# A change to a kernel

A Trainium2 kernel in Tile for eight cores. Each change is traced through the code before it is run; then its result is given, and at the end why.

## The inputs

From the reference program:

~~~python
D_MODEL = 2048
BATCH = 1
SEQ = 256
DEPTH = 2
POOL_WIDTH = D_MODEL // 2
POOL_WINDOWS = (2, 4, 8, 16)
POOL_GROUP = POOL_WIDTH // len(POOL_WINDOWS)
HEAD_DIM = 128
N_HEADS = (D_MODEL - POOL_WIDTH) // HEAD_DIM
N_KV = 2
GROUP_SIZE = N_HEADS // N_KV
ATT_WIDTH = N_HEADS * HEAD_DIM
KV_WIDTH = N_KV * HEAD_DIM
CMP_LEN = 32
CMP_STRIDE = 16
SLC_LEN = 64
SLC_TOPK = 16
WIN = 512
Q_BLOCK = 128
SLC_Q_CHUNK = 32
D_FF = -(-8 * D_MODEL // (3 * 256)) * 256
IN_COLS = POOL_WIDTH + ATT_WIDTH + 6 * KV_WIDTH + 3 * N_HEADS
NORM_EPS = 1e-6
NEG_INF = -1e30
FORCE_BONUS = 1e3
kernel_name = "hymba_pool_nsa_alibi_adaln_block"
_drawn_inputs = setup_float32
def setup_float32(seed: int = 0) -> dict:
    key = jax.random.key(0)
    ks = jax.random.split(key, 17)
    f32 = jnp.float32
    nrm = lambda k, shape, s: jax.random.normal(k, shape, f32) * s
    L = DEPTH
    return {
        "x": nrm(ks[0], (BATCH, SEQ, D_MODEL), 1.0),
        "c": nrm(ks[1], (BATCH, D_MODEL), 1.0),
        "w_ada": nrm(ks[2], (L, D_MODEL, 6 * D_MODEL), 0.5 * D_MODEL ** -0.5),
        "b_ada": nrm(ks[3], (L, 6 * D_MODEL), 0.02),
        "norm_g": 1.0 + nrm(ks[4], (L, 2, D_MODEL), 0.05),
        "w_in": nrm(ks[5], (L, D_MODEL, IN_COLS), D_MODEL ** -0.5),
        "q_gain": 1.0 + nrm(ks[6], (L, HEAD_DIM), 0.05),
        "k_gain": 1.0 + nrm(ks[7], (L, 3, HEAD_DIM), 0.05),
        "pe_cmp": nrm(ks[8], (L, 2, CMP_LEN, HEAD_DIM), 0.5),
        "w_cmp1": nrm(ks[9], (L, 2, CMP_LEN * HEAD_DIM, HEAD_DIM), (CMP_LEN * HEAD_DIM) ** -0.5),
        "w_cmp2": nrm(ks[10], (L, 2, HEAD_DIM, HEAD_DIM), HEAD_DIM ** -0.5),
        "w_pool": nrm(ks[11], (L, len(POOL_WINDOWS), POOL_GROUP, POOL_GROUP), POOL_GROUP ** -0.5),
        "pool_scale": 1.0 + nrm(ks[12], (L, POOL_WIDTH), 0.05),
        "w_out": nrm(ks[13], (L, D_MODEL, D_MODEL), D_MODEL ** -0.5),
        "w_gate_up": nrm(ks[14], (L, D_MODEL, 2 * D_FF), D_MODEL ** -0.5),
        "w_down": nrm(ks[15], (L, D_FF, D_MODEL), D_FF ** -0.5),
    }
def setup_float32(seed=0):
    import zlib
    import numpy as np
    out = dict(_drawn_inputs(seed))
    spreads = {}
    factors = {'q_gain': 8.0, 'k_gain': 8.0, 'pool_scale': 4.175}
    for name, (base, spread) in spreads.items():
        noise = np.random.default_rng([zlib.crc32(name.encode()), seed]).standard_normal(out[name].shape)
        drawn = base * np.exp(spread * noise) if base else spread * noise
        out[name] = __import__('jax').numpy.asarray(drawn.astype(out[name].dtype))
    for name, factor in factors.items():
        out[name] = (out[name] * factor).astype(out[name].dtype)
    return out
def setup_inputs():
    return {k: jnp.asarray(v).astype(jnp.bfloat16) for k, v in setup_float32(0).items()}
~~~

## The kernel

This version passes the check below. Parts that the changes do not touch are left out, as marked.

~~~python
import numpy as np
import ml_dtypes
import concourse.bass as bass
from concourse import mybir
ALL = ("core_a", "core_b", "hbm")
AF = mybir.ActivationFunctionType
OP = mybir.AluOpType
AX = mybir.AxisListType
BF = mybir.dt.bfloat16
F32 = mybir.dt.float32
GROUPS = [list(range(8))]
T, D, L = 256, 2048, 2
# ... lines 13 to 15 left out
BLOCKS = [[0], [1]]
# ... lines 17 to 28 left out
def _tables():
# ... lines 30 to 47 left out
    cols = np.zeros((8, 128, 16), np.float32)
# ... lines 49 to 61 left out
    return alibi.astype(ml_dtypes.bfloat16), pool.astype(ml_dtypes.bfloat16), cols
def kernel(tc, ins, outs):
# ... lines 64 to 68 left out
    cols_d = nc.inline_tensor(cols_np, name="cols_tab")
    ident_d = nc.inline_tensor(np.eye(128, dtype=np.float32), name="ident_tab")
    identb_d = nc.inline_tensor(np.eye(128, dtype=ml_dtypes.bfloat16), name="identb_tab")
    SYNC = mybir.DependencyInfo(mybir.DependencyClass.Sync, mybir.DependencyReason.DATA)
    stream = []
    def wdma(out_ap, in_ap, cost=1.0):
        d = nc.sync.dma_start(out=out_ap, in_=in_ap)
        n = 2 * cost
        for e in out_ap.shape:
            n *= e
        after = 0
        for prev, pn in reversed(stream):
            if after + n > WINDOW_BYTES:
                tc.add_manual_dep(d.ins, prev.ins.name, SYNC, reason="weight stream window")
                break
            after += pn
        stream.append((d, n))
        return d
    pid = nc.sync.partition_id()
    rr = pid % 4
    gg = pid // 4
    vpid = nc.vector.partition_id()
    cst = tc.sbuf_pool(name="cst", bufs=1)
    wp = tc.sbuf_pool(name="wp", bufs=1)
    ap_ = tc.sbuf_pool(name="act", bufs=1)
    ps_acc = tc.psum_pool(name="ps_acc", bufs=4)
    ps_sm = tc.psum_pool(name="ps_sm", bufs=4)
    with cst as cst, wp as wp, ap_ as act, ps_acc as ps_acc, ps_sm as ps_sm:
        def acc(shape, dt=F32):
            return ps_acc.tile(shape, dt, name="acc", tag="acc")
# ... lines 99 to 124 stand in the diff
        def load_ada(l, j):
            t = wp.tile([128, 16, 256], BF, name=f"ada{j}", tag=f"ada{j % 3}")
            src = ins["w_ada"][l, :, bass.ds(pid * 256 + j * 2048, 256)].rearrange("(k p) n -> p k n", p=128)
# ... lines 128 to 158 stand in the diff
            wdma(wo[:, 0:8], src[:, 0:8])
            wdma(wo[:, 8:16], src[:, 8:16])
            W[l]["o"] = wo
        def load_gu(l):
            ts = []
            for k4 in range(4):
                t = wp.tile([128, 4, 2, 768], BF, name=f"w_gu{k4}")
                for k in range(4):
                    kk = k4 * 4 + k
                    s = ins["w_gate_up"][l, kk * 128 : (kk + 1) * 128, :].rearrange("p (s c n) -> p s c n", s=2, c=8)
                    wdma(t[:, k, :, 0:FF], s[:, :, bass.ds(pid, 1), :].rearrange("p s c n -> p s (c n)"))
                ts.append(t)
# ... lines 171 to 178 stand in the diff
                src = ins["w_down"][l, 0:640, q * 512 : q * 512 + 512].rearrange("(k p) n -> p k n", p=128)
                wdma(t[:, 0:3], src[:, 0:3])
# ... lines 181 to 188 stand in the diff
                for i in range(L):
                    wdma(
                        pe_raw[32 * i : 32 * i + 32, :],
                        ins["pe_cmp"][i, 0].rearrange("l (h d) -> l h d", h=2)[:, bass.ds(rr % 2, 1), :].rearrange("l h d -> l (h d)"),
# ... lines 193 to 203 stand in the diff
            load_ada(l, 4)
            load_gu(l)
            load_ada(l, 5)
            load_down(l)
        vps = small([128, 58], BF)
        nc.tensor.transpose(vps[:], vr[:], identb[0:58, 0:58])
        vc = cst.tile([128, 58], F32, name="vc")
        nc.vector.tensor_copy(vc[:], vps[:])
        th = cst.tile([128, 16], F32, name="cth")
        nc.scalar.activation(th[:], vc[:, 0:16], AF.Tanh, scale=0.5)
        cs = cst.tile([128, 16], F32, name="cs")
        nc.vector.scalar_tensor_tensor(out=cs[:], in0=th[:], scalar=1.0, in1=vc[:, 0:16], op0=OP.add, op1=OP.mult)
        cond = cst.tile([128, 16], BF, name="cond")
        nc.vector.tensor_scalar(out=cond[:], in0=cs[:], scalar1=0.5, scalar2=None, op0=OP.mult)
        qg = cst.tile([128, 2], F32, name="qg")
        nc.vector.tensor_scalar(out=qg[:], in0=vc[:, 48:50], scalar1=128.0**-0.5, scalar2=None, op0=OP.mult)
        mg = cst.tile([128, 2], F32, name="mg")
        for l in range(L):
            k = 50 + 3 * l
            nc.vector.tensor_scalar(out=mg[:, l : l + 1], in0=vc[:, k + 1 : k + 2], scalar1=cols[:, 1:2], scalar2=cols[:, 3:4], op0=OP.mult, op1=OP.add)
# ... lines 224 to 233 stand in the diff
                nc.tensor.transpose(xps[:, ft, tt * 128 : tt * 128 + 128], xa[:, tt, ft * 128 : ft * 128 + 128], identb[:])
        X = []
        for b, blk in enumerate(BLOCKS):
            n = 128 * len(blk)
            xt = act.tile([128, 2, n], F32, name=f"x{b}_0")
            nc.vector.tensor_copy(xt[:], xps[:, :, blk[0] * 128 : blk[0] * 128 + n])
            X.append(xt)
        MOD = [dict() for _ in range(L)]
        def ada(l, j):
            w = W[l]["ada", j]
            p = small([128, 2])
            for ft in range(2):
                for k in range(16):
                    nc.tensor.matmul(p[:, ft : ft + 1], lhsT=w[:, k, ft * 128 : ft * 128 + 128], rhs=cond[:, k : k + 1], start=k == 0, stop=k == 15)
            m = cst.tile([128, 2], F32, name=f"mod{l}_{j}")
            c0 = 16 + 12 * l + 2 * j
            nc.vector.tensor_tensor(out=m[:], in0=p[:], in1=vc[:, c0 : c0 + 2], op=OP.add)
            if j in (1, 4):
                g0 = 40 + 4 * l + (0 if j == 1 else 2)
                nc.vector.scalar_tensor_tensor(out=m[:], in0=m[:], scalar=1.0, in1=vc[:, g0 : g0 + 2], op0=OP.add, op1=OP.mult)
            if j == 5:
                nc.vector.tensor_scalar(out=m[:], in0=m[:], scalar1=0.5, scalar2=None, op0=OP.mult)
            MOD[l][j] = m
# ... lines 257 to 267 left out
        def rsq(p, m, scale, expo, nm):
            n = p.shape[0]
            t = act.tile([n, m], F32, name=f"{nm}_ms")
# ... lines 271 to 274 left out
        def bcast(r, blk_n, nm, psum=None):
# ... lines 276 to 279 left out
        def norm_send(l, b, which):
            nb = len(BLOCKS[b])
            n = 128 * nb
            xt = X[b]
            w = 2 * (n + 1)
            wt = w + 2 * nb
            snd = act.tile([128, wt], BF, name=f"snd{b}")
            sv = snd[:, 0:w].rearrange("p (f n) -> p f n", f=2)
            gp, sh = MOD[l][1 if which == 0 else 4], MOD[l][0 if which == 0 else 3]
            sq = act.tile([128, 2, n], BF, name=f"xsq{b}")
            nc.scalar.activation(sq[:], xt[:], AF.Square)
            p = small([128, nb])
            for i in range(nb):
                for ft in range(2):
                    nc.tensor.matmul(p[:, i : i + 1], lhsT=sq[:, ft, i * 128 : i * 128 + 128], rhs=ones[:], start=ft == 0, stop=ft == 1)
            for ft in range(2):
                nc.vector.tensor_scalar(out=sv[:, ft, 0:n], in0=xt[:, ft, :], scalar1=gp[:, ft : ft + 1], scalar2=None, op0=OP.mult)
            nc.vector.tensor_copy(sv[:, :, n : n + 1], sh[:].rearrange("p (f o) -> p f o", o=1))
            nc.vector.tensor_copy(snd[:, w:wt].bitcast(F32), p[:])
            rcv = act.tile([128, 8, wt], BF, name=f"rcv{which}_{b}", tag=f"rcv_{b}")
            gather(rcv[:], snd[:])
            R[b] = rcv
        def rstd(b, which):
            nb = len(BLOCKS[b])
            n = 128 * nb
            rcv = R[b]
            w = 2 * (n + 1)
            ss = act.tile([128, nb], F32, name=f"ss{b}")
            nc.vector.tensor_reduce(out=ss[:], in_=rcv[:, :, w : w + 2 * nb].bitcast(F32).rearrange("p r t -> p t r"), axis=AX.X, op=OP.add)
            r = rsq(ss[:], nb, 1.0 / D, cols[:, 6 : 6 + nb], f"x{b}")
            yield
            bp = bcast(r, nb, "x")
            bc = act.tile([128, n], F32, name=f"rbc{which}_{b}", tag=f"rbc_{b}")
            nc.scalar.copy(bc[:], bp[:])
# ... lines 314 to 317 left out
        def proj_mm(b, lhs, m):
            n = 128 * len(BLOCKS[b])
# ... lines 320 to 323 left out
        def proj_ev(b, p, m, nm):
            n = 128 * len(BLOCKS[b])
            bias = act.tile([128, 1], F32, name=f"{nm}_b{b}")
            nc.vector.tensor_copy(bias[0:m], p[0:m, n : n + 1])
            t = act.tile([128, n], F32, name=f"{nm}_t{b}", tag=f"{dict(u0='hg', u1='mn').get(nm, nm)}_t{b}")
            nc.vector.tensor_tensor(out=t[0:m], in0=p[0:m, 0:n], in1=BC[b][0:m, :], op=OP.mult)
            return t, bias
        def headnorm(t, bias, b, gain, expo, dst, nm):
            nb = len(BLOCKS[b])
# ... lines 333 to 338 stand in the diff
            r = rsq(p[:], nb, 1.0 / 128, expo, f"{nm}{b}")
            m = act.tile([128, n], F32, name=f"{nm}_m{b}", tag=f"hn_m{b}")
            nc.vector.tensor_scalar(out=m[:], in0=t[:], scalar1=bias[:], scalar2=None, op0=OP.add)
            yield
# ... lines 343 to 348 stand in the diff
            t = act.tile([128, 1], F32, name="hidpe")
            nc.vector.tensor_copy(t[:], p[:])
            KV[l]["hidpe"] = t
        KV = [dict() for _ in range(L)]
        R, BC = {}, {}
        def dims(b):
            n = 128 * len(BLOCKS[b])
            if len(BLOCKS) == 1:
                return n, 0, 15
            return (n, 0, 7) if b == 0 else (n, 7, 15)
        def kv_stage(l, b):
            n, jl, jh = dims(b)
            nb = n // 128
            t0 = BLOCKS[b][0] * 128
            nj = jh - jl
            kvw = n + 32
            kch = KV[l]["kch"]
            snd = act.tile([128, kvw], BF, name=f"kvs{b}")
            if 2 * nj < 32:
                nc.gpsimd.memset(snd[:, n + 2 * nj : kvw], 0.0)
            rs = rstd(b, 0)
            next(rs)
            ph = proj_mm(b, lambda k: W[l]["hg"][:, k, :], 88)
# ... lines 372 to 388 stand in the diff
            gr = act.tile([128, n], F32, name=f"gr{b}")
            nc.vector.tensor_scalar(out=gr[64:88, :], in0=t[64:88, :], scalar1=bias[64:88], scalar2=None, op0=OP.add)
            yield
            for _ in hn:
                pass
            rk = act.tile([128, 8, kvw], BF, name=f"rkv{b}")
            gather(rk[:], snd[:])
            KV[l]["rk", b] = rk
            gp = small([128, nb, 3])
            for i in range(nb):
                nc.tensor.matmul(gp[:, i, :], lhsT=gr[64:88, i * 128 : i * 128 + 128], rhs=cols[64:88, 8:11], start=True, stop=True)
            gt = act.tile([128, nb, 3], F32, name=f"gt{b}")
            nc.scalar.activation(gt[:], gp[:], AF.Tanh, scale=0.5)
            gates = act.tile([128, nb, 3], F32, name=f"gates{b}")
            nc.vector.tensor_scalar(out=gates[:], in0=gt[:], scalar1=1.0, scalar2=0.5, op0=OP.add, op1=OP.mult)
            if BLOCKS[b][0] == 0:
                nc.vector.tensor_scalar(out=gates[:, 0, 0:1], in0=gates[:, 0, 0:1], scalar1=cols[:, 4:5], scalar2=None, op0=OP.mult)
            KV[l]["gates", b] = gates
        def qu_stage(l, b):
            nb = len(BLOCKS[b])
            n = 128 * nb
            s2 = act.tile([128, 2 * n], BF, name=f"s2_{b}")
            KV[l]["s2", b] = s2
            pq = proj_mm(b, lambda k: W[l]["q"][:, k, :], 128)
            tq, bq = proj_ev(b, pq, 128, "q")
# ... lines 414 to 425 stand in the diff
            tu, bu = proj_ev(b, pu1, 128, "u1")
            nc.scalar.activation(uT[:, 1, :], tu[:], AF.Identity, bias=bu[:])
            yield
            zp = small([128, nb, 128])
            for i in range(nb):
                for ct in range(2):
                    nc.tensor.matmul(zp[:, i, :], lhsT=uT[:, ct, i * 128 : i * 128 + 128], rhs=W[l]["pl"][:, ct, :], start=ct == 0, stop=ct == 1)
            z = act.tile([128, nb, 128], BF, name=f"z{b}")
            nc.scalar.copy(z[:], zp[:])
            KV[l]["z", b] = z
            yield
            pp = small([128, n])
            for i, tt in enumerate(BLOCKS[b]):
# ... lines 439 to 445 left out
            nc.vector.tensor_scalar(out=s2[:, 0:n], in0=pp[:], scalar1=vc[:, 56 + l : 57 + l], scalar2=None, op0=OP.mult)
        def zfind(l, tt):
            for b, blk in enumerate(BLOCKS):
                if tt in blk:
                    return KV[l]["z", b][:, blk.index(tt), :]
        def kfind(l, kt):
            for b, blk in enumerate(BLOCKS):
                if kt in blk:
                    return KV[l]["kv", b], KV[l]["v", b], blk.index(kt)
        def attend(l, b):
            n, jl, jh = dims(b)
            nj = jh - jl
            nb = n // 128
            s2, gates, qT, kcT = KV[l]["s2", b], KV[l]["gates", b], KV[l]["qT", b], KV[l]["kcT"]
            rk = KV[l]["rk", b]
            kv = act.tile([128, 4, n + 32], BF, name=f"kvg{b}")
            nc.vector.tensor_copy(
                kv[:].bitcast(mybir.dt.uint16), rk[:].bitcast(mybir.dt.uint16)[:, bass.ds((vpid // 4) * 4, 4), :]
            )
# ... lines 465 to 470 stand in the diff
                sp = acc([128, 2, nk * 128])
                SP[i] = sp
                for s in range(2):
                    nc.tensor.matmul(sp[:, s, :], lhsT=identb[:], rhs=alibi[:, tt, 0 : nk * 128], start=True, stop=False)
                    for kt in range(nk):
                        kk, _, ki = kfind(l, kt)
                        nc.tensor.matmul(
                            sp[:, s, kt * 128 : kt * 128 + 128],
                            lhsT=qT[:, i * 128 : i * 128 + 128],
                            rhs=kk[:, 2 * s, ki * 128 : ki * 128 + 128],
# ... lines 481 to 493 stand in the diff
                nc.vector.tensor_reduce(out=NM[i][:, 1:3], in_=SP[i][:], axis=AX.X, op=OP.max, negate=True)
            yield
            vps_ = small([128, nb, 2, 128], BF)
            for i in range(nb):
                for s in range(2):
                    nc.tensor.transpose(vps_[:, i, s, :], kv[:, 1 + 2 * s, i * 128 : i * 128 + 128], identb[:])
            kp = small([128, nj])
            nc.tensor.matmul(kp[:], lhsT=W[l]["c2"][:, 0, :], rhs=hb[:, 0, :], start=True, stop=True)
            ksq = act.tile([128, nj], BF, name=f"ksq{b}")
            nc.scalar.activation(ksq[:], kp[:], AF.Square)
            kf = act.tile([128, nj], F32, name=f"kf{b}")
            nc.vector.tensor_copy(kf[:], kp[:])
            vp = small([nj, 128])
            nc.tensor.matmul(vp[:], lhsT=hb[:, 1, :], rhs=W[l]["c2"][:, 1, :], start=True, stop=True)
            for i, tt in enumerate(BLOCKS[b]):
# ... lines 509 to 514 left out
            vcm = act.tile([nj, 128], BF, name=f"vcm{b}")
            nc.vector.tensor_copy(vcm[:], vp[:])
            KV[l]["cmp"].append((vcm, jl, jh))
            yield
            ss_ = small([nj, 1])
            nc.tensor.matmul(ss_[:], lhsT=ksq[:], rhs=ones[:], start=True, stop=True)
            r = rsq(ss_[:], 1, 1.0 / 128, cols[0:nj, 6:7], f"kc{b}")
            yield
            bp = small([128, nj])
            nc.tensor.matmul(bp[:], lhsT=r[:].to_broadcast([nj, 128]), rhs=ident[0:nj, 0:nj], start=True, stop=True)
            nc.vector.scalar_tensor_tensor(out=kcT[:, jl:jh], in0=kf[:], scalar=vc[:, 50 + 3 * l : 51 + 3 * l], in1=bp[:], op0=OP.mult, op1=OP.mult)
            for i, tt in enumerate(BLOCKS[b]):
                nk = tt + 1
                njt = 7 if (len(BLOCKS) == 2 and b == 0) else 15
                cmps = KV[l]["cmp"][: (1 if njt == 7 else None)]
                P, sm, nm = PP[i], SM[i], NM[i]
# ... lines 531 to 549 left out
                for ci, (_, a0, a1) in enumerate(cmps):
                    nc.tensor.transpose(tp[0 : a1 - a0, 2 * nk + ci, :], Pc[:, a0:a1], identb[:])
# ... lines 552 to 554 left out
                for ci, (_, a0, a1) in enumerate(cmps):
                    nc.scalar.copy(PTc[0 : a1 - a0, ci, :], tp[0 : a1 - a0, 2 * nk + ci, :])
                yield
                op_ = small([128, 128])
                first = True
                for s in range(2):
                    for kt in range(nk):
                        _, vv, vi = kfind(l, kt)
                        nc.tensor.matmul(op_[:], lhsT=vv[:, vi, s, :], rhs=PT[:, s * nk + kt, :], start=first, stop=False)
                        first = False
                for ci, (vcm_, a0, a1) in enumerate(cmps):
                    nc.tensor.matmul(op_[:], lhsT=vcm_[:], rhs=PTc[0 : a1 - a0, ci, :], start=False, stop=ci == len(cmps) - 1)
                nc.scalar.copy(s2[:, n + i * 128 : n + i * 128 + 128], op_[:])
            rc = act.tile([128, 8, 2 * n], BF, name=f"rc2_{b}", tag=f"b8_{b}")
            gather(rc[:], s2[:])
            KV[l]["rc", b] = rc
        def out_stage(l, b):
            n = 128 * len(BLOCKS[b])
            rc = KV[l]["rc", b]
            p = acc([128, 2, n])
            for ft in range(2):
                for s in range(2):
                    for r in range(8):
                        nc.tensor.matmul(
                            p[:, ft, :],
                            lhsT=W[l]["o"][:, s * 8 + r, ft * 128 : ft * 128 + 128],
                            rhs=rc[:, r, s * n : s * n + n],
                            start=s == 0 and r == 0,
                            stop=s == 1 and r == 7,
                        )
            xn = act.tile([128, 2, n], F32, name=f"x{b}_1")
            g1 = MOD[l][2]
# ... lines 587 to 601 stand in the diff
            for i in range(6):
                p = acc([128, 2, n + 1])
                m = 128 if i < 5 else 64
                for h in range(2 if i < 5 else 1):
                    for k in range(16):
                        g = gu[k // 4]
                        lhs = g[:, k % 4, h, i * 128 : i * 128 + 128] if i < 5 else g[:, k % 4, 0, 640:768]
                        nc.tensor.matmul(p[:, h, :], lhsT=lhs, rhs=ktile(R[b], k, n), start=k == 0, stop=k == 15)
                if i == 0:
                    for _ in rs:
                        pass
                bc = BC[b]
                bb = act.tile([128, 3], F32, name=f"gub{b}", tag=f"gub{b}_{i % 2}")
                gs = act.tile([128, 2, n], F32, name=f"gs{b}", tag=f"gs{b}_{i % 2}")
                if i < 5:
                    nc.vector.tensor_copy(bb[:, 0:2], p[:, :, n])
                    nc.vector.tensor_tensor(out=gs[:], in0=p[:, :, 0:n], in1=bc[:].rearrange("p (o n) -> p o n", o=1).to_broadcast([128, 2, n]), op=OP.mult)
                else:
                    nc.vector.tensor_copy(bb[0:m, 0:1], p[0:m, 0, n : n + 1])
                    nc.vector.tensor_copy(bb[0:m, 1:2], p[64 : 64 + m, 0, n : n + 1])
                    nc.vector.tensor_tensor(out=gs[0:m, 0, :], in0=p[0:m, 0, 0:n], in1=bc[0:m, :], op=OP.mult)
                    nc.vector.tensor_tensor(out=gs[0:m, 1, :], in0=p[64 : 64 + m, 0, 0:n], in1=bc[64 : 64 + m, :], op=OP.mult)
                nc.vector.tensor_scalar(out=bb[0:m, 2:3], in0=bb[0:m, 0:1], scalar1=0.5, scalar2=None, op0=OP.mult)
                th = act.tile([128, n], F32, name=f"th{b}", tag=f"th{b}_{i % 2}")
# ... lines 626 to 635 stand in the diff
            snd = act.tile([128, 8, 2 * n], BF, name=f"ys{b}", tag=f"b8_{b}")
            d, last = W[l]["d"]
            for s in range(8):
                p = acc([128, 2 * n])
                for ft in range(2):
                    for k in range(6):
                        c0 = s * 256 + ft * 128
                        lhs = d[c0 // 512][:, k, c0 % 512 : c0 % 512 + 128] if k < 5 else last[:, c0 : c0 + 128]
                        nc.tensor.matmul(p[:, ft * n : ft * n + n], lhsT=lhs, rhs=A[:, k, :], start=k == 0, stop=k == 5)
                if s % 2:
                    nc.scalar.copy(snd[:, s, :], p[:])
                else:
                    nc.vector.tensor_copy(snd[:, s, :], p[:])
                if s % 2:
                    yield
            rc = act.tile([128, 8, 2 * n], BF, name=f"yr{b}")
            alltoall(rc[:], snd[:])
            KV[l]["yr", b] = rc
        def sum_stage(l, b):
            n = 128 * len(BLOCKS[b])
            rc = KV[l]["yr", b]
            p = acc([128, 2 * n])
            for r in range(8):
                nc.tensor.matmul(p[:], lhsT=identb[:], rhs=rc[:, r, :], start=r == 0, stop=r == 7)
            xn = act.tile([128, 2, n], F32, name=f"x{b}_0")
            g2 = MOD[l][5]
            for ft in range(2):
                nc.vector.scalar_tensor_tensor(
                    out=xn[:, ft, :], in0=p[:, ft * n : ft * n + n], scalar=g2[:, ft : ft + 1], in1=X[b][:, ft, :], op0=OP.mult, op1=OP.add
                )
            X[b] = xn
        def final(b):
            nb = len(BLOCKS[b])
            snd = act.tile([128, nb, 256], BF, name=f"fs{b}", tag=f"b8_{b}")
            for i in range(nb):
                p = small([128, 256])
                for ft in range(2):
                    nc.tensor.transpose(p[:, ft * 128 : ft * 128 + 128], X[b][:, ft, i * 128 : i * 128 + 128], ident[:])
                nc.vector.tensor_copy(snd[:, i, :], p[:])
            rc = act.tile([128, 8, nb * 256], BF, name=f"fr{b}", tag=f"yr{b}")
            gather(rc[:], snd[:].rearrange("p t f -> p (t f)"))
            FIN[b] = rc
        FIN = {}
        def store(b):
            for i, tt in enumerate(BLOCKS[b]):
                eng = nc.sync if b % 2 == 0 else nc.scalar
                eng.dma_start(
                    out=out[0, tt * 128 : tt * 128 + 128, :].rearrange("p (r f) -> p r f", r=8),
                    in_=FIN[b][:, :, i * 256 : i * 256 + 256],
                )
# ... lines 686 to 748 stand in the diff
~~~

## The check

Each version is built for the chip and then run in the instruction-level simulator with its race detector on. The run must end, and the outputs must be finite and agree with the reference within bounds. A version can fail by a data race, a semaphore race, a deadlock, NaN or inf, wrong values, a read of memory that it has not written, or a refusal by the build. The simulator fills memory that was never written with NaN and refuses most reads of bytes that still belong to an earlier tile. Tile gives a tile its slot at its first write; tiles of one tag take their slots in the order in which the code first writes them, while other ready work may be reordered; a deadlock over slots is found when the kernel is built. The race detector takes semaphore waits and drains, with what follows from them, as order. Queue order serves between TensorE's matmuls and transposes, except in the row-tile case below; on another engine it does not order a compute instruction's write after an earlier compute instruction's read, whatever the distance. It also counts as data races, when nothing orders them, two engines on one PSUM bank and 32-partition quadrant, reads included; two matmuls from different row tiles of one tiling mode into one bank and quadrant; and two Pool instructions in which different Q7 cores both read or both write the same 16 partitions, the cores being counted from each operand's start partition. A wait on an engine's compute instruction covers its earlier compute instructions. Most reads of SBUF or PSUM bytes last written under another tensor's name are refused, padding included.

## Change 1, to the kernel above

~~~diff
--- before.py
+++ after.py
@@ -99,26 +99,27 @@
         def small(shape, dt=F32):
             return ps_sm.tile(shape, dt, name="smps", tag="smps")
         vr = cst.tile([58, 128], BF, name="vr")
+        cols = cst.tile([128, 16], F32, name="cols")
+        xa = cst.tile([128, 2, 256], BF, name="xa")
+        identb = cst.tile([128, 128], BF, name="identb")
+        ident = cst.tile([128, 128], F32, name="ident")
         nc.scalar.dma_start(out=vr[0:16, :], in_=ins["c"].rearrange("o (k p) -> (o k) p", p=128))
-        identb = cst.tile([128, 128], BF, name="identb")
-        nc.sync.dma_start(out=identb[:], in_=identb_d[:, :])
-        xa = cst.tile([128, 2, 256], BF, name="xa")
-        nc.sync.dma_start(out=xa[:], in_=ins["x"][0].rearrange("(t p) f -> p t f", p=128))
-        ident = cst.tile([128, 128], F32, name="ident")
-        nc.sync.dma_start(out=ident[:], in_=ident_d[:, :])
-        for l in range(L):
-            nc.sync.dma_start(
-                out=vr[16 + 12 * l : 28 + 12 * l, :],
-                in_=ins["b_ada"][l : l + 1, :].rearrange("o (j c e) -> (o j) c e", j=6, c=8)[:, bass.ds(pid, 1), :].rearrange(
-                    "j c (f p) -> j (c f) p", p=128
-                ),
-            )
+        nc.scalar.dma_start(out=identb[:], in_=identb_d[:, :])
+        nc.scalar.dma_start(out=xa[:], in_=ins["x"][0].rearrange("(t p) f -> p t f", p=128))
+        nc.scalar.dma_start(out=ident[:], in_=ident_d[:, :])
         nc.scalar.dma_start(out=vr[40:48, :], in_=ins["norm_g"].rearrange("l i (f p) -> (l i f) p", p=128))
         nc.scalar.dma_start(out=vr[48:50, :], in_=ins["q_gain"][:, :])
         nc.scalar.dma_start(out=vr[50:56, :], in_=ins["k_gain"].rearrange("l i p -> (l i) p"))
         nc.scalar.dma_start(out=vr[56:58, :], in_=ins["pool_scale"][:, :])
-        cols = cst.tile([128, 16], F32, name="cols")
-        nc.sync.dma_start(out=cols[:], in_=cols_d[bass.ds(pid, 1)].rearrange("o p n -> p (o n)"))
+        def pid_loads():
+            for l in range(L):
+                nc.sync.dma_start(
+                    out=vr[16 + 12 * l : 28 + 12 * l, :],
+                    in_=ins["b_ada"][l : l + 1, :].rearrange("o (j c e) -> (o j) c e", j=6, c=8)[:, bass.ds(pid, 1), :].rearrange(
+                        "j c (f p) -> j (c f) p", p=128
+                    ),
+                )
+            nc.sync.dma_start(out=cols[:], in_=cols_d[bass.ds(pid, 1)].rearrange("o p n -> p (o n)"))
         ones = cst.tile([128, 1], BF, name="ones")
         nc.vector.memset(ones[:], 1.0)
         W = [dict() for _ in range(L)]
@@ -128,31 +129,32 @@
             for k0, k1 in ((0, 6), (6, 11), (11, 16)):
                 wdma(t[:, k0:k1], src[:, k0:k1])
             W[l]["ada", j] = t
-        def load_in(l):
-            w = ins["w_in"][l]
-            def col(o, n):
-                return w[:, bass.ds(o, n)].rearrange("(k p) n -> p k n", p=128)
+        def col(l, o, n):
+            return ins["w_in"][l][:, bass.ds(o, n)].rearrange("(k p) n -> p k n", p=128)
+        def load_kv(l):
             hg = wp.tile([128, 16, 88], BF, name="w_hg")
-            wdma(hg[:, :, 0:64], col((rr // 2) * 256 + gg * 128 + (rr % 2) * 64 + 2048, 64), 2.0)
-            wdma(hg[:, :, 64:88], w[:, 3584:3608].rearrange("(k p) n -> p k n", p=128), 2.0)
+            wdma(hg[:, :, 0:64], col(l, (rr // 2) * 256 + gg * 128 + (rr % 2) * 64 + 2048, 64), 2.0)
+            wdma(hg[:, :, 64:88], ins["w_in"][l][:, 3584:3608].rearrange("(k p) n -> p k n", p=128), 2.0)
             mn = wp.tile([128, 16, 128], BF, name="w_mn")
             for h in (0, 8):
-                wdma(mn[:, h : h + 8], col(rr * 256 + gg * 128 + 2560, 128)[:, h : h + 8], 2.0)
+                wdma(mn[:, h : h + 8], col(l, rr * 256 + gg * 128 + 2560, 128)[:, h : h + 8], 2.0)
+            c1 = wp.tile([64, 32, 128], BF, name="w_c1")
+            c1s = ins["w_cmp1"][l, 0].rearrange("(l h d) n -> h d l n", l=32, h=2)[bass.ds(rr % 2, 1)].rearrange("h d l n -> d (h l) n")
+            for h in (0, 16):
+                wdma(c1[:, h : h + 16], c1s[:, h : h + 16], 2.0)
+            W[l].update(hg=hg, mn=mn, c1=c1)
+        def load_qu(l):
             wq = wp.tile([128, 16, 128], BF, name="w_q")
             for h in (0, 8):
-                wdma(wq[:, h : h + 8], col(pid * 128 + 1024, 128)[:, h : h + 8], 2.0)
+                wdma(wq[:, h : h + 8], col(l, pid * 128 + 1024, 128)[:, h : h + 8], 2.0)
             wu = wp.tile([128, 16, 256], BF, name="w_u")
-            wdma(wu[:, 0:8], col((pid // 2) * 256, 256)[:, 0:8])
-            wdma(wu[:, 8:16], col((pid // 2) * 256, 256)[:, 8:16])
-            W[l].update(hg=hg, mn=mn, q=wq, u=wu)
-        def load_cmp(l):
-            c1 = wp.tile([64, 32, 128], BF, name="w_c1")
-            wdma(c1[:], ins["w_cmp1"][l, 0].rearrange("(l h d) n -> h d l n", l=32, h=2)[bass.ds(rr % 2, 1)].rearrange("h d l n -> d (h l) n"))
+            wdma(wu[:, 0:8], col(l, (pid // 2) * 256, 256)[:, 0:8])
+            wdma(wu[:, 8:16], col(l, (pid // 2) * 256, 256)[:, 8:16])
             c2 = wp.tile([128, 2, 128], BF, name="w_c2")
             wdma(c2[:], ins["w_cmp2"][l].rearrange("i p n -> p i n"))
             wpl = wp.tile([128, 2, 128], BF, name="w_pl")
             wdma(wpl[:], ins["w_pool"][l, 0].rearrange("(k p) n -> p k n", p=128))
-            W[l].update(c1=c1, c2=c2, pl=wpl)
+            W[l].update(q=wq, u=wu, c2=c2, pl=wpl)
         def load_out(l):
             wo = wp.tile([128, 16, 256], BF, name="w_o")
             src = ins["w_out"][l].rearrange("(k p) n -> p k n", p=128)
@@ -171,8 +173,7 @@
             W[l]["gu"] = ts
         def load_down(l):
             ts = []
-            last = wp.tile([128, 2048], BF, name="w_dl")
-            nc.gpsimd.memset(last[64:128, :], 0.0)
+            last = LAST[l]
             wdma(last[0:64, :], ins["w_down"][l, 640:704, :])
             for q in range(4):
                 t = wp.tile([128, 5, 512], BF, name=f"w_d{q}")
@@ -181,8 +182,17 @@
                 wdma(t[:, 3:5], src[:, 3:5])
                 ts.append(t)
             W[l]["d"] = (ts, last)
+        LAST = [cst.tile([128, 2048], BF, name=f"w_dl{l}") for l in range(L)]
+        AT = []
+        for b, blk in enumerate(BLOCKS):
+            AT.append(cst.tile([128, 6, 128 * len(blk)], BF, name=f"A{b}"))
+            nc.gpsimd.memset(AT[b][64:128, 5, :], 0.0)
+        for l in range(L):
+            nc.gpsimd.memset(LAST[l][64:128, :], 0.0)
         for l in range(L):
             load_ada(l, 0)
+            if l == 0:
+                pid_loads()
             load_ada(l, 1)
             if l == 0:
                 pe_raw = cst.tile([64, 64], BF, name="pe_raw")
@@ -193,11 +203,11 @@
                     )
                 alibi = cst.tile([128, 2, 272], BF, name="alibi")
                 ptab = cst.tile([128, 3, 128], BF, name="ptab")
-            load_in(l)
+            load_kv(l)
+            load_qu(l)
             if l == 0:
                 wdma(alibi[:], alibi_d[bass.ds(pid, 1)].rearrange("o p t n -> p (o t) n"))
                 wdma(ptab[:], pool_d[bass.ds(pid // 2, 1)].rearrange("o p t n -> p (o t) n"))
-            load_cmp(l)
             load_ada(l, 2)
             load_out(l)
             load_ada(l, 3)
@@ -224,10 +234,7 @@
             nc.vector.scalar_tensor_tensor(
                 out=mg[:, l : l + 1], in0=vc[:, k + 2 : k + 3], scalar=cols[:, 2:3], in1=mg[:, l : l + 1], op0=OP.mult, op1=OP.add
             )
-        peps = small([64, 64], BF)
-        nc.tensor.transpose(peps[:], pe_raw[:], identb[0:64, 0:64])
         peT = cst.tile([64, 64], BF, name="peT")
-        nc.vector.tensor_copy(peT[:], peps[:])
         xps = small([128, 2, 256], BF)
         for tt in range(2):
             for ft in range(2):
@@ -333,6 +340,7 @@
             n = 128 * nb
             sq = act.tile([128, n], BF, name=f"{nm}_sq{b}")
             nc.scalar.activation(sq[:], t[:], AF.Square, bias=bias[:])
+            yield
             p = small([128, nb])
             for i in range(nb):
                 nc.tensor.matmul(p[:, i : i + 1], lhsT=sq[:, i * 128 : i * 128 + 128], rhs=ones[:], start=True, stop=True)
@@ -343,6 +351,10 @@
             bp = bcast(r, nb, nm)
             nc.vector.scalar_tensor_tensor(out=dst, in0=m[:], scalar=gain, in1=bp[:], op0=OP.mult, op1=OP.mult)
         def pe_bias(l):
+            if l == 0:
+                peps = small([64, 64], BF)
+                nc.tensor.transpose(peps[:], pe_raw[:], identb[0:64, 0:64])
+                nc.vector.tensor_copy(peT[:], peps[:])
             p = small([128, 1])
             for i in range(32):
                 nc.tensor.matmul(p[:], lhsT=W[l]["c1"][:, i, :], rhs=peT[:, 32 * l + i : 32 * l + i + 1], start=i == 0, stop=i == 31)
@@ -372,17 +384,20 @@
             pm = proj_mm(b, lambda k: W[l]["mn"][:, k, :], 128)
             for _ in rs:
                 pass
+            tm, bm = proj_ev(b, pm, 128, "mn")
+            hn = headnorm(tm, bm, b, mg[:, l : l + 1], expo2[:, 0:nb], snd[:, 0:n], "mn")
+            next(hn)
             t, bias = proj_ev(b, ph, 88, "hg")
             nc.scalar.activation(kch[:, t0 : t0 + n], t[0:64, :], AF.Identity, bias=bias[0:64])
-            tm, bm = proj_ev(b, pm, 128, "mn")
-            hn = headnorm(tm, bm, b, mg[:, l : l + 1], expo2[:, 0:nb], snd[:, 0:n], "mn")
-            yield
+            yield
+            next(hn)
+            if KV[l].get("hidpe") is None:
+                pe_bias(l)
             hp = small([128, nj])
             for i in range(32):
                 nc.tensor.matmul(
                     hp[:], lhsT=W[l]["c1"][:, i, :], rhs=kch[:, i + 16 * jl : i + 16 * (jh - 1) + 1 : 16], start=i == 0, stop=i == 31
                 )
-            next(hn)
             nc.vector.tensor_scalar(
                 out=snd[:, n : n + 2 * nj].bitcast(F32), in0=hp[:], scalar1=KV[l]["hidpe"][:], scalar2=0.5, op0=OP.add, op1=OP.mult
             )
@@ -414,12 +429,14 @@
             qT = act.tile([128, n], BF, name=f"qT{b}")
             KV[l]["qT", b] = qT
             hn = headnorm(tq, bq, b, qg[:, l : l + 1], cols[:, 6 : 6 + nb], qT[:], "q")
+            next(hn)
+            yield
             pu0 = proj_mm(b, lambda k: W[l]["u"][:, k, 0:128], 128)
             next(hn)
-            yield
             uT = act.tile([128, 2, n], BF, name=f"uT{b}")
             tu, bu = proj_ev(b, pu0, 128, "u0")
             nc.scalar.activation(uT[:, 0, :], tu[:], AF.Identity, bias=bu[:])
+            yield
             pu1 = proj_mm(b, lambda k: W[l]["u"][:, k, 128:256], 128)
             for _ in hn:
                 pass
@@ -465,6 +482,13 @@
             KV[l]["kv", b] = kv
             v = act.tile([128, nb, 2, 128], BF, name=f"v{b}")
             KV[l]["v", b] = v
+            hv = kv[:, :, n : n + 2 * nj].bitcast(F32)
+            hs = act.tile([128, 2, nj], F32, name=f"hs{b}")
+            nc.vector.tensor_tensor(out=hs[:], in0=hv[:, 0:4:2, :], in1=hv[:, 1:4:2, :], op=OP.add)
+            th = act.tile([128, 2, nj], F32, name=f"hth{b}")
+            nc.scalar.activation(th[:], hs[:], AF.Tanh)
+            hb = act.tile([128, 2, nj], BF, name=f"hb{b}")
+            nc.vector.scalar_tensor_tensor(out=hb[:], in0=th[:], scalar=1.0, in1=hs[:], op0=OP.add, op1=OP.mult)
             SP = {}
             for i, tt in enumerate(BLOCKS[b]):
                 nk = tt + 1
@@ -481,13 +505,6 @@
                             start=False,
                             stop=kt == nk - 1,
                         )
-            hv = kv[:, :, n : n + 2 * nj].bitcast(F32)
-            hs = act.tile([128, 2, nj], F32, name=f"hs{b}")
-            nc.vector.tensor_tensor(out=hs[:], in0=hv[:, 0:4:2, :], in1=hv[:, 1:4:2, :], op=OP.add)
-            th = act.tile([128, 2, nj], F32, name=f"hth{b}")
-            nc.scalar.activation(th[:], hs[:], AF.Tanh)
-            hb = act.tile([128, 2, nj], BF, name=f"hb{b}")
-            nc.vector.scalar_tensor_tensor(out=hb[:], in0=th[:], scalar=1.0, in1=hs[:], op0=OP.add, op1=OP.mult)
             NM, SM, PP = {}, {}, {}
             for i, tt in enumerate(BLOCKS[b]):
                 NM[i] = act.tile([128, 3], F32, name=f"nm{tt}")
@@ -587,15 +604,13 @@
             for ft in range(2):
                 nc.vector.scalar_tensor_tensor(out=xn[:, ft, :], in0=p[:, ft, :], scalar=g1[:, ft : ft + 1], in1=X[b][:, ft, :], op0=OP.mult, op1=OP.add)
             X[b] = xn
-        def tails(l):
-            for q in range(4):
-                t = W[l]["gu"][q]
-                nc.gpsimd.tensor_copy(t[:, :, 0, 704:768], t[:, :, 1, 640:704])
+        def tails(l, q):
+            t = W[l]["gu"][q]
+            nc.scalar.copy(t[:, :, 0, 704:768], t[:, :, 1, 640:704])
         def gu_stage(l, b):
             n = 128 * len(BLOCKS[b])
-            A = act.tile([128, 6, n], BF, name=f"A{b}")
+            A = AT[b]
             KV[l]["A", b] = A
-            nc.gpsimd.memset(A[64:128, 5, :], 0.0)
             gu = W[l]["gu"]
             rs = rstd(b, 1)
             next(rs)
@@ -626,10 +641,11 @@
                 nc.scalar.activation(th[0:m], gs[0:m, 0, :], AF.Tanh, scale=0.5, bias=bb[0:m, 2:3])
                 gb = act.tile([128, n], F32, name=f"gb{b}", tag=f"gb{b}_{i % 2}")
                 nc.scalar.activation(gb[0:m], gs[0:m, 0, :], AF.Identity, bias=bb[0:m, 0:1])
+                if b == 0 and i < 4:
+                    tails(l, i)
                 yield
-                p1 = act.tile([128, n], F32, name=f"p1{b}", tag=f"p1{b}_{i % 2}")
-                nc.vector.scalar_tensor_tensor(out=p1[0:m], in0=th[0:m], scalar=1.0, in1=gb[0:m], op0=OP.add, op1=OP.mult)
-                nc.vector.scalar_tensor_tensor(out=A[0:m, i, :], in0=gs[0:m, 1, :], scalar=bb[0:m, 1:2], in1=p1[0:m], op0=OP.add, op1=OP.mult)
+                nc.vector.scalar_tensor_tensor(out=th[0:m], in0=th[0:m], scalar=1.0, in1=gb[0:m], op0=OP.add, op1=OP.mult)
+                nc.vector.scalar_tensor_tensor(out=A[0:m, i, :], in0=gs[0:m, 1, :], scalar=bb[0:m, 1:2], in1=th[0:m], op0=OP.add, op1=OP.mult)
         def down_stage(l, b):
             n = 128 * len(BLOCKS[b])
             A = KV[l]["A", b]
@@ -686,63 +702,72 @@
         expo2 = cst.tile([128, 2], F32, name="expo2")
         for i in range(2):
             nc.vector.tensor_copy(expo2[:, i : i + 1], cols[:, 0:1])
-        def run(g):
-            for _ in g:
-                pass
-        def weave(*gens):
-            live = list(gens)
-            while live:
-                for g in list(live):
+        def run(g, n=1000):
+            for _ in range(n):
+                try:
+                    next(g)
+                except StopIteration:
+                    return
+        def go(seq, **gens):
+            for w in seq.split():
+                if w[0] in "0123456789":
+                    ada(int(w[0]), int(w[1]))
+                elif w in gens and callable(gens[w]):
+                    gens[w]()
+                else:
                     try:
-                        next(g)
+                        next(gens[w])
                     except StopIteration:
-                        live.remove(g)
-        def steps(*fns):
-            for f in fns:
-                f()
-                yield
+                        pass
+            for g in gens.values():
+                if not callable(g):
+                    run(g)
         E = mybir.EngineType
-        with tc.manual_schedule(engines={E.PE, E.DVE, E.Activation}):
+        with tc.manual_schedule(engines={E.PE, E.DVE, E.Activation, E.Pool}):
             ada(0, 0)
             ada(0, 1)
             norm_send(0, 0, 0)
             norm_send(0, 1, 0)
-            pe_bias(0)
+            G = {}
             for l in range(L):
                 KV[l]["kch"] = act.tile([64, 256], BF, name="kch")
                 KV[l]["kcT"] = act.tile([128, 16], BF, name="kcT")
                 KV[l]["cmp"] = []
-                weave(kv_stage(l, 0), kv_stage(l, 1))
-                weave(qu_stage(l, 0), qu_stage(l, 1))
-                weave(attend(l, 0), steps(lambda: ada(l, 2)), attend(l, 1))
-                ada(l, 3)
-                ada(l, 4)
-                out_stage(l, 0)
-                norm_send(l, 0, 1)
-                out_stage(l, 1)
-                norm_send(l, 1, 1)
-                tails(l)
-                run(gu_stage(l, 0))
-                ada(l, 5)
-                run(gu_stage(l, 1))
-                run(down_stage(l, 0))
-                g = down_stage(l, 1)
-                next(g)
-                next(g)
+                A = dict(kA=kv_stage(l, 0), qA=qu_stage(l, 0), aA=attend(l, 0))
+                B = dict(kB=kv_stage(l, 1), qB=qu_stage(l, 1), aB=attend(l, 1))
+                F = dict(
+                    oA=lambda: (out_stage(l, 0), norm_send(l, 0, 1)),
+                    oB=lambda: (out_stage(l, 1), norm_send(l, 1, 1)),
+                )
+                FA = dict(gA=gu_stage(l, 0), dA=down_stage(l, 0))
+                if l == 0:
+                    go(
+                        "kA kB kA kB kA kB qA qB qA qB qA qB qA qB qA qB "
+                        "02 aA aA aB aA aB aA aB aA aB aA aB aB 03 04 oA oB "
+                        "gA gA gA gA gA gA gA 05 dA dA dA dA dA",
+                        **A, **B, **F, **FA,
+                    )
+                else:
+                    go(
+                        "kA qA dP kA qA kA dP dP dP dP dP qA qA qA 12 aA aA 13 aA sP aA aA aA "
+                        "kB qB kB qB kB 14 oA qB qB qB gA aB gA aB gA aB gA aB gA aB gA aB gA "
+                        "dA dA oB dA dA dA 15",
+                        **A, **B, **F, **FA, dP=G["dB"], sP=lambda: (sum_stage(0, 1), norm_send(1, 1, 0)),
+                    )
+                gB = gu_stage(l, 1)
+                G["dB"] = down_stage(l, 1)
                 if l + 1 < L:
-                    ada(l + 1, 0)
-                    ada(l + 1, 1)
+                    go(
+                        "10 gB gB gB 11 gB sA gB gB gB",
+                        gB=gB, sA=lambda: (sum_stage(0, 0), norm_send(1, 0, 0)),
+                    )
                     pe_bias(l + 1)
-                sum_stage(l, 0)
-                if l + 1 < L:
-                    norm_send(l + 1, 0, 0)
                 else:
-                    final(0)
-                run(g)
-                sum_stage(l, 1)
-                if l + 1 < L:
-                    norm_send(l + 1, 1, 0)
-                else:
+                    go(
+                        "gB gB gB gB sA gB gB gB dB",
+                        gB=gB, sA=lambda: (sum_stage(l, 0), final(0)), dB=G["dB"],
+                    )
+                    sum_stage(l, 1)
                     final(1)
             store(0)
             store(1)
~~~

### Trace

1. The hunks in order.
 - 99–128: the `cst` tiles `cols`, `xa`, `identb` and `ident` are declared earlier. Three loads move from `nc.sync` to `nc.scalar`. The `pid` loads go into `pid_loads()`.
 - 128–159: `load_in`/`load_cmp` become `load_kv`/`load_qu`, and `c1` loads in two halves.
 - 171–188: `w_dl` becomes `w_dl0`/`w_dl1` in `cst`. `A0`/`A1` move to `cst` as `AT`. The Pool memsets move to the start.
 - 224, 343: the `peps` transpose moves into `pe_bias(0)`.
 - 333: `headnorm` gains a first `yield`.
 - 372, 414: the `kv_stage` and `qu_stage` steps are re-cut.
 - 465/481: the `hs`/`th`/`hb` chain moves before the scores.
 - 587: `tails` takes one quarter on ScalarE.
 - 626: `p1` is dropped and `th` is written in place.
 - 686: `weave` becomes `go` strings, and Pool joins the manual engines.

2. Loads. `vr` rows 16:40 come from `pid_loads()`, called at build after `load_ada(0, 0)`. `vr` is read by `nc.tensor.transpose(vps[:], vr[:], ...)` only after the load loop, so the writes precede the read in the code. `cols` is likewise written there before `mg` reads `cols[:, 1:2]`. Each tile keeps its own name. The suspicion of an unwritten read closes with `if l == 0: pid_loads()`.

3. Padding. `LAST[l]` rows 64:128 are zeroed by `nc.gpsimd.memset(LAST[l][64:128, :], 0.0)`, and rows 0:64 by the `wdma` of 640:704. `down_stage` takes `lhs = last[:, c0 : c0 + 128]`, all 128 rows, and all are written. `AT[b][64:128, 5, :]` is zeroed once; `gu_stage` writes `A[0:m, 5, :]` with m = 64, so the zeros survive into layer 1. This closes.

4. In-place `th`. `scalar_tensor_tensor(out=th[0:m], in0=th[0:m], ..., in1=gb[0:m])` uses one fp32 access pattern with identical input and output. Its reader follows on VectorE under a Tile dependency. Nothing breaks here.

5. `tails(l, q)`. `gA` trip i emits quarter i for i = 0..3. The copy reads `t[:, :, 1, 640:704]` and writes `t[:, :, 0, 704:768]`. Only i = 5 reads column 640:768 of half 0. Trips 0..4 read `i * 128 : i * 128 + 128` up to 640 in both halves. All four copies therefore precede i = 5 in the code.

6. Weight slots on the sync queue. `ada{j % 3}` has one slot per tag. `load_ada(1, 0)` needs `03` consumed, `load_ada(1, 2)` needs `05`, and `load_ada(1, 3)` needs `10`. The strings put `03 04` before `gA`, `05` before `dA`, and `10`/`11` into the `gB` run. `w_d*` of layer 1 needs the last `dP`, which comes before the layer-1 `dA`. No cycle shows in these.

7. The step counts.
 - `headnorm` now has two yields. The first `next` makes `sq`. The second makes `p`, `rsq` and `m`. The third makes `bp` and the final product that reads `in0=m[:]`.
 - `kv_stage` has yields after `kch` and after `gr`, so three calls. Call 1 does `next(hn)` (`sq`). Call 2 does `next(hn)` (`m`). Call 3 does `for _ in hn` (final).
 - `qu_stage` has four yields, so five calls. Call 1 does `next(hn)` (`sq`). Call 2 does `pu0` and `next(hn)` (`m`). Call 3 does `pu1` and the remainder of `hn`.

8. Layer 0: `kA kB kA kB kA kB qA qB ...`. Both `kv_stage` generators end before any `qu_stage` call. Tags carrying `{b}` separate A from B. Every tile of `hn_m0` from `kA` is read in call 3 of `kA`, before call 2 of `qA` writes the next one. Layer 0 is orderly for this tag.

9. Layer 1: `kA qA dP kA qA kA ...`. Here `kA` and `qA` share b = 0 and overlap. Which tags do both use?
 - `mn_t0`/`hg_t0` are shared with `u1`/`u0`. `hg_t0` is last read by `gr` in `kA` call 2, and `u0` writes it in `qA` call 2, which follows. `mn_t0` is read up to `m` in `kA` call 2, and `u1` writes it in `qA` call 3. Both close.
 - `hn_m0`: the line is `m = act.tile([128, n], F32, name=f"{nm}_m{b}", tag=f"hn_m{b}")`. The tag omits `nm`, so `mn_m0` and `q_m0` share it, and `ap_ = tc.sbuf_pool(name="act", bufs=1)` gives it a single slot.

10. The order of `hn_m0` by hand, all on VectorE:
 - `kA` call 2: `nc.vector.tensor_scalar(out=m[:], in0=t[:], ...)` first-writes `mn_m0`, which takes the slot.
 - `qA` call 2: `next(hn)` first-writes `q_m0`, which needs the slot.
 - `kA` call 3: `for _ in hn` emits `scalar_tensor_tensor(out=dst, in0=m[:], ..., in1=bp[:])`, the last read of `mn_m0`.
 The slot is released only after every accessor of `mn_m0`, so the second item waits for the third.

11. Could the scheduler run the third ahead of the second? Both are VectorE instructions inside `with tc.manual_schedule(engines={E.PE, E.DVE, E.Activation, E.Pool})`, so VectorE keeps the written order. The third stands behind the second in that order. The second waits for a release that depends on the third. That is a closed cycle. A second slot would break it, but `bufs=1` is the pool's setting and the tile line names no other. Moreover, layer-0 evidence does not help, since the overlap exists only in the layer-1 string.

12. Remaining places, briefly. `dP` uses b = 1 tags (`b8_1`, `yr1`) with no b = 0 overlap. `hidpe` for layer 1 is written after the layer-0 `kv_stage` readers. `kB` in layer 1 starts after `sP` has set `R[1]`. In layer 1, `qB qB` call 2 falls between `kB` call 2 and call 3 only if the string says so: `kB qB kB qB kB` does exactly that, so `hn_m1` has the same cycle again. The deletion of `p1` frees 2048 bytes per partition, while the second `w_dl` adds 4096. The growth is small, and the total cannot be formed from the printed lines.

13. Weighing. No printed line suggests a race or a bad operand ahead of this. The cycle over `hn_m0` in layer 1 is certain on every schedule that keeps VectorE's written order, and a slot deadlock is found while the kernel is built, before any simulation. The forecast is a deadlock, with `q_m0` waiting on `mn_m0`.

Verdict before the run: it deadlocks (chance of passing: 4 in 100).

### Result

The version deadlocked.

~~~text
concourse.bass_interp.DeadlockException: Deadlock detected!
Tile q_m0_2246 (needed by I-2247, InstTensorScalarPtr from kernel.py::349) is waiting for a slot of tag 'hn_m0' of pool 'act' (bufs=1); all of that tag's slots are held by mn_m0_2185.
Tile ada5_287 (needed by I-288, InstDMACopy from kernel.py::75) is waiting for a slot of tag 'ada2' of pool 'wp' (bufs=1); all of that tag's slots are held by ada2_252.
Tile acc_2311 (needed by I-2312, InstMatmult from kernel.py::660) is waiting for a slot of tag 'acc' (without tag= or offset=, a tile's tag is its name) of pool 'ps_acc' (bufs=4); all of that tag's slots are held by acc_2223, acc_2269, acc_2283, acc_2297.
If the tiles on a line above must be live at the same time, raise bufs= for their tag or give some of them another tag.
Core 0, ins I-289, InstDMACopy from kernel.py::75 deadlocked waiting for instruction I-288, InstDMACopy from kernel.py::75 to start in instruction I-289
Core 0, ins I-290, InstDMACopy from kernel.py::75 deadlocked waiting for instruction I-289, InstDMACopy from kernel.py::75 to start in instruction I-290
Core 0, ins I-302, InstDMACopy from kernel.py::75 deadlocked waiting for instruction I-297, InstDMACopy from kernels/tile_own
~~~

## Trying a fix

Steps 9 to 12 found it: `q_m0_2246` waits on `mn_m0_2185` for the one `hn_m0` slot; `ada5_287` and `acc_2311` queue behind. Separately, layer 1 calls `gA` seven times, which is what `gu_stage` needs; the second hunk adds an eighth call, which emits nothing.

~~~diff
--- before.py
+++ after.py
@@ -346,7 +346,7 @@
                 nc.tensor.matmul(p[:, i : i + 1], lhsT=sq[:, i * 128 : i * 128 + 128], rhs=ones[:], start=True, stop=True)
             r = rsq(p[:], nb, 1.0 / 128, expo, f"{nm}{b}")
+            yield
             m = act.tile([128, n], F32, name=f"{nm}_m{b}", tag=f"hn_m{b}")
             nc.vector.tensor_scalar(out=m[:], in0=t[:], scalar1=bias[:], scalar2=None, op0=OP.add)
-            yield
             bp = bcast(r, nb, nm)
             nc.vector.scalar_tensor_tensor(out=dst, in0=m[:], scalar=gain, in1=bp[:], op0=OP.mult, op1=OP.mult)
@@ -752,5 +752,5 @@
                         "kA qA dP kA qA kA dP dP dP dP dP qA qA qA 12 aA aA 13 aA sP aA aA aA "
                         "kB qB kB qB kB 14 oA qB qB qB gA aB gA aB gA aB gA aB gA aB gA aB gA "
-                        "dA dA oB dA dA dA 15",
+                        "gA dA dA oB dA dA dA 15",
                         **A, **B, **F, **FA, dP=G["dB"], sP=lambda: (sum_stage(0, 1), norm_send(1, 1, 0)),
                     )
~~~

Each `m` is now written and last read within one step, so `hn_m0` and `hn_m1` never overlap, at no cost in space. `mn_t0` lives until `kA` call 3, still before `u1` takes its slot in `qA` call 3; block 1 matches. The seventh `gA` writes `A[0:64, 5, :]` before `dA`. The left-out lines of `attend` and the collectives remain the main risk, moderate. Chance of passing: 77 in 100.

The patched version passed the check.

The pass confirms that making `m` in the step that reads it clears the slot wait, in block 0 and block 1. It cures the deadlock without ordering more than needed, and gives up only having `m` ready one step early. The seventh `gA` follows from the count of `gu_stage`'s yields; the patched version was not run on a chip.

## Why change 1 failed

The rule that decides the case is that a tag's slot is freed after its last accessor, and that an engine under manual order cannot pass a blocked instruction. Before the change, `weave(kv_stage(l, 0), kv_stage(l, 1))` finished before `qu_stage` began, so the shared tag was safe.

Another rule: a generator's last writes may come after its last `yield`, so the six yields in `gu_stage` need seven calls before `down_stage` reads `A`, and the layer-1 string gives `gA` seven. The earlier `run(gu_stage(l, 0))` always finished it.

On a chip. The build stops while the instructions are being ordered, so no program exists and nothing reaches a chip.

The trace in hindsight. The forecast was right, and steps 9 to 11 decided it. Step 11 rested on a reading of `manual_schedule` that no line of the kernel spells out; the message bears it out for this case.

Step 12's second cycle, over `hn_m1` in `kB qB kB qB kB`, follows from the code, but no message shows it; the patched version removes it with the same move of `m`.

Step 7 counts the calls of `headnorm`, `kv_stage` and `qu_stage` but not those of `gu_stage`, and step 5 places the `tails` copies before i = 5 without asking whether i = 5 is finished before `dA`. In layer 1 it was: the seventh `gA` comes ahead of `dA dA` in the string, so `A[0:64, 5, :]` holds layer 1's values when `dA` reads it. As `AT` persists in `cst`, those bytes were written in layer 0, so no unwritten read would show a missing seventh call. Step 3 looked at the zeros in that tile, not at the other half. The build stopped before any values were compared. The doubts about the loads, the padding, the in-place `th` and the weight slots, closed in steps 2 to 6, are supported by the patched version, which passes and changes none of those lines except the layer-1 string, by one `gA`.

To carry over. When a change interleaves generators that used to run one after the other, list every tag the two share in a `bufs=1` pool and check, step by step in the new order, that the last read of one tile is written before the first write of the next on an engine with fixed order. Count also the calls each generator gets before its result is read: where the result is written after the last `yield`, it needs one more call than it has yields.
